# A change to a kernel

A Trainium2 kernel in Tile for eight cores. Each change is traced through the code before it is run; then its result is given, and at the end why.

## The inputs

From the reference program:

~~~python
D_MODEL = 2048
BATCH = 1
SEQ = 256
DEPTH = 2
N_MIXERS = 2
EPS = 1e-6
CONV_WIDTH = 4
SSD_EXPAND = 2
SSD_D_INNER = SSD_EXPAND * D_MODEL
SSD_HEAD_DIM = 64
SSD_HEADS = SSD_D_INNER // SSD_HEAD_DIM
SSD_GROUPS = 8
SSD_HEADS_PER_GROUP = SSD_HEADS // SSD_GROUPS
SSD_D_STATE = 128
SSD_CHUNK = 128
SSD_BC_WIDTH = SSD_GROUPS * SSD_D_STATE
SSD_CONV_DIM = SSD_D_INNER + 2 * SSD_BC_WIDTH
SSD_PROJ = SSD_D_INNER + SSD_CONV_DIM + SSD_HEADS
ML_D_INNER = 2 * D_MODEL
ML_HEADS = 8
ML_V_DIM = ML_D_INNER // ML_HEADS
ML_QK_DIM = ML_V_DIM // 2
ML_QK_WIDTH = 2 * ML_HEADS * ML_QK_DIM
ML_CHUNK = 64
ML_PROJ = ML_QK_WIDTH + 3 * ML_D_INNER + 2 * ML_HEADS
N_SSD = (DEPTH + 1) // 2
N_ML = DEPTH // 2
kernel_name = "hybrid_ssd_mlstm_adaln_trunk"
F32 = jnp.float32
~~~

The reference program's inputs, by name, type and shape, before any split over the cores:

~~~text
x: bfloat16 [1, 256, 2048]
c: bfloat16 [1, 2048]
norm_w: bfloat16 [2, 2048]
ada_w: bfloat16 [2, 2048, 6144]
ada_b: bfloat16 [2, 6144]
ssd_w_in: bfloat16 [1, 2048, 10304]
ssd_conv_w: bfloat16 [1, 4, 6144]
ssd_conv_b: bfloat16 [1, 6144]
ssd_dt_bias: bfloat16 [1, 64]
ssd_a_log: bfloat16 [1, 64]
ssd_d: bfloat16 [1, 64]
ssd_norm_w: bfloat16 [1, 4096]
ssd_w_out: bfloat16 [1, 4096, 2048]
ml_w_in: bfloat16 [1, 2048, 16400]
ml_conv_w: bfloat16 [1, 4, 4096]
ml_conv_b: bfloat16 [1, 4096]
ml_igate_b: bfloat16 [1, 8]
ml_fgate_b: bfloat16 [1, 8]
ml_norm_w: bfloat16 [1, 4096]
ml_w_out: bfloat16 [1, 4096, 2048]
final_norm_w: bfloat16 [2048]
~~~

## The kernel

This version passes the check below. Parts that the changes do not touch are left out, as marked.

~~~python
from concourse import mybir
import concourse.bass as bass
BF = mybir.dt.bfloat16
F32 = mybir.dt.float32
AF = mybir.ActivationFunctionType
ALU = mybir.AluOpType
AX = mybir.AxisListType
ALL = ("core_a", "core_b", "hbm")
GROUPS = [list(range(8))]
EPS = 1e-6
def input_shard_spec():
    return {
        "ssd_w_out": (None, ALL, None),
        "ml_w_out": (None, ALL, None),
        "ssd_norm_w": (None, ALL),
        "ml_norm_w": (None, ALL),
        "ssd_dt_bias": (None, ALL),
        "ssd_a_log": (None, ALL),
        "ssd_d": (None, ALL),
        "ml_igate_b": (None, ALL),
        "ml_fgate_b": (None, ALL),
    }
def kernel(tc, ins, outs):
# ... lines 24 to 32 left out
    with stack:
        cst = stack.enter_context(tc.sbuf_pool(name="cst", bufs=1))
        wp = stack.enter_context(tc.sbuf_pool(name="wp", bufs=12))
        psA = stack.enter_context(tc.psum_pool(name="psA", bufs=3))
        psM = stack.enter_context(tc.psum_pool(name="psM", bufs=2))
        psY = stack.enter_context(tc.psum_pool(name="psY", bufs=1))
        psS = stack.enter_context(tc.psum_pool(name="psS", bufs=2))
        def acc_t():
            return psA.tile([128, 4, 128], F32, name="acc")
        def mm_t():
            return psM.tile([128, 512], F32, name="mm")
        def sm_t():
            return psS.tile([128, 512], F32, name="sm")
        def wchunk():
            return wp.tile([128, 16, 256], BF, name="wch")
        def t_(shape, dt, name, tag=None):
            return cst.tile(shape, dt, name=name, tag=tag or name)
        def tt(out, a, b, op):
            return dve.tensor_tensor(out=out, in0=a, in1=b, op=op)
        def sts(out, a, s, op0, b, op1):
            return dve.scalar_tensor_tensor(out=out, in0=a, scalar=s, in1=b, op0=op0, op1=op1)
        ET = mybir.EngineType
        stack.enter_context(tc.manual_schedule(engines={ET.PE, ET.Activation, ET.DVE, ET.SP}))
        identf = t_([128, 128], F32, "identf")
# ... lines 57 to 59 left out
        onesb = t_([128, 128], BF, "onesb")
        dve.memset(onesb[:], 1.0)
        onesf = t_([128, 128], F32, "onesf")
# ... lines 63 to 65 left out
        tri = t_([128, 256], F32, "tri")
# ... lines 67 to 69 left out
        negm = t_([128, 128], BF, "negm")
# ... lines 71 to 73 left out
        i3 = t_([72, 8], BF, "i3")
# ... lines 75 to 79 left out
        a3 = t_([72, 256], BF, "a3")
# ... lines 81 to 90 left out
        def ada_bias(l):
            act.dma_start(out=rowsE[0:6, :],
                          in_=ab[l, :, ds(apid * 256, 256)].rearrange("s (j f) -> s j f", f=128))
        ada_bias(0)
        act.dma_start(out=rowsE[6:10, :], in_=ins["norm_w"][:, ds(apid * 256, 256)].rearrange("l (j f) -> l j f", f=128))
        brow = t_([1, 536], BF, "brow")
# ... lines 97 to 103 left out
        def load_ada(l, s, parts=4):
            w = wchunk()
            n = 16 // parts
            for h in range(parts):
                last = sp.dma_start(out=w[:, n * h:n * h + n, :],
                                    in_=ada[l][:, n * h:n * h + n, ds(pid * 256 + s * 2048, 256)])
            return w
# ... lines 111 to 117 left out
        pool.dma_start(out=brow[0:1, 24:536], in_=ins["ssd_conv_b"][0:1, ds(gpid * 512, 512)])
        pool.dma_start(out=rows[42:46, :], in_=ins["ssd_norm_w"].rearrange("l (j f) -> (l j) f", f=128))
        xo = t_([32, 2048], BF, "xo", "eBB")
        for h in range(2):
            pool.dma_start(out=xo[16 * h:16 * h + 16, :], in_=ins["x"][0, ds(gpid * 16 + 128 * h, 16), :])
        def dep(inst, on, sync, reason):
            nm = lambda x: getattr(x, "ins", x)
            tc.add_manual_dep(nm(inst), nm(on).name, mybir.DependencyInfo(
                mybir.DependencyClass.Sync if sync else mybir.DependencyClass.NoSync, mybir.DependencyReason.DATA), reason=reason)
        Wi = ins["ssd_w_in"][0].rearrange("(k p) c -> p k c", p=128)
        Wm = ins["ml_w_in"][0].rearrange("(k p) c -> p k c", p=128)
        w_dt = t_([128, 16, 8], BF, "w_dt")
        sp.dma_start(out=w_dt[:], in_=Wi[:, :, ds(pid * 8 + 10240, 8)])
        def load_cols(W, off, stride):
            w = wchunk()
            for h in range(4):
                lds.append(sp.dma_start(out=w[:, 4 * h:4 * h + 4, :], in_=W[:, 4 * h:4 * h + 4, ds(pid * stride + off, 256)]))
            return w
        lds = []
        w_x = [load_cols(Wi, 4096 + 256 * i, 512) for i in range(2)]
        ident = t_([128, 128], BF, "ident")
        dve.tensor_copy(ident[:], identf[:])
        tiny = t_([1, 2], F32, "tiny")
        def preload(f):
            act.activation(tiny[0:1, 0:1], nhalf[0:1, 0:1], f)
        cs = t_([16, 128], F32, "cs")
        act.activation(cs[:], crow[:], AF.Silu)
        ps = sm_t()
        pe.matmul(ps[:, 0:16], cs[:], identf[0:16, 0:16], start=True, stop=True)
        c2 = t_([128, 16, 2], BF, "c2")
        dve.tensor_copy(c2[:, :, 0], ps[:, 0:16])
        tt(c2[:, :, 1], ps[:, 0:16], c2[:, :, 0], ALU.subtract)
        def gemv(ps, off, w):
            for j in range(2):
                for k in range(16):
                    o = 2 * (off + j)
                    pe.matmul(ps[:, o:o + 2], w[:, k, j * 128:(j + 1) * 128], c2[:, k, :], start=(k == 0), stop=(k == 15))
        def exchange(dst, src, stream, **kw):
            with tc.collective(replica_groups=GROUPS, shared_outs=[dst], sems=1, stream=stream) as cc:
                inc = cc.remote_dma_broadcast_einops(dst, src, remote_sem=cc.sems[0], **kw)
                cc.wait_inc(cc.sems[0], inc, acquire=[dst])
                return cc.last_trigger
        def fold2(out, ps, n, bias):
            v = ps[:, 0:2 * n].rearrange("p (c two) -> p c two", two=2)
            tt(out, v[:, :, 0], bias, ALU.add)
            tt(out, out, v[:, :, 1], ALU.add)
        powx = []
        ssx = t_([128, 2], F32, "ssx")
        rx = t_([128, 2], F32, "rx")
        xTr = t_([128, 16, 256], BF, "xTr", "s2")
        xnT = [[t_([128, 8, 128], F32, "xnT%d%d" % (h, i), "n%d%d" % (h, i)) for i in range(2)] for h in range(2)]
        rbs = [t_([128, 128], F32, "rb%d" % h) for h in range(2)]
        def colscale(out, col, n=128):
            dg = t_([128, 128], F32, "dg")
            dve.tensor_scalar(out=dg[0:n, 0:n], in0=identf[0:n, 0:n], scalar1=col, scalar2=None, op0=ALU.mult)
            pe.matmul(out, onesf[0:n, :], dg[0:n, 0:n], start=True, stop=True)
        def x_square(h):
            junk = t_([128, 2048], BF, "junk", ("eAA", "eAB")[h])
            act.activation(junk[:], xt[h][:], AF.Square, accum_out=ssx[:, h:h + 1])
        def x_rstd(h):
            dve.tensor_scalar(out=ssx[:, h:h + 1], in0=ssx[:, h:h + 1], scalar1=1.0 / 2048, scalar2=EPS, op0=ALU.mult, op1=ALU.add)
            powx.append(pool.tensor_tensor(out=rx[:, h:h + 1], in0=ssx[:, h:h + 1], in1=nhalf[:], op=ALU.pow))
        def x_bcast(h):
            ps = sm_t()
            colscale(ps[:, 0:128], rx[:, h:h + 1])
            dve.tensor_copy(rbs[h][:], ps[:, 0:128])
        def x_tr(h, kk, eng):
            ps = mm_t()
            for k2 in range(4):
                k = 4 * kk + k2
                pe.matmul(ps[:, 128 * k2:128 * k2 + 128], xt[h][:, k * 128:k * 128 + 128], ident[:], start=True, stop=True)
            v = ps[:].rearrange("p (a b) -> p a b", a=4)
            o = xTr[:, 4 * kk:4 * kk + 4, 128 * h:128 * h + 128]
            if eng is act:
                act.copy(o, v)
            else:
                dve.tensor_copy(o, v)
        def x_norm(h, kks=range(4)):
            for kk in kks:
                tt(xnT[h][kk // 2][:, 4 * (kk % 2):4 * (kk % 2) + 4, :], xTr[:, 4 * kk:4 * kk + 4, 128 * h:128 * h + 128],
                   rbs[h][:].unsqueeze(1).to_broadcast([128, 4, 128]), ALU.mult)
        x_square(0)
        x_tr(0, 0, dve)
        x_tr(0, 1, dve)
        x_rstd(0)
        x_tr(0, 2, act)
        x_tr(0, 3, act)
        m0 = t_([128, 4], F32, "m0")
        M0 = t_([128, 8, 4], F32, "M0")
        ps = sm_t()
        pe.matmul(ps[:, 0:16], rowsE[:], ident[0:16, 0:16], start=True, stop=True)
        prm = t_([128, 16], F32, "prm")
        dve.tensor_copy(prm[:], ps[:, 0:16])
        psm = sm_t()
        gemv(psm, 2, w_sc0)
        gemv(psm, 0, w_sh0)
        fold2(m0[:], psm, 4, prm[:, 0:4])
        sts(m0[:, 2:4], m0[:, 2:4], 1.0, ALU.add, prm[:, 6:8], ALU.mult)
        trig0 = exchange(M0[:], m0[:], "m0", repeat="R p f -> S p R f")
        for p_ in powx:
            dep(trig0, p_, False, "token norms before the exchange")
        dep(lds[4], trig0, True, "loads behind the modulation exchange")
        x_bcast(0)
        x_square(1)
        x_rstd(1)
        x_norm(0)
        for b in range(3):
            dve.tensor_copy(i3[32 * b:32 * b + 8, :], ident[32 * b:32 * b + 8, 32 * b:32 * b + 8])
        sel8 = t_([8, 8, 16], BF, "sel8")
        dve.tensor_copy(sel8[:], ident[0:8, 0:8].unsqueeze(2).to_broadcast([8, 8, 16]))
        for kk in range(4):
            x_tr(1, kk, act)
        prsT = t_([128, 32], F32, "prs")
        prs = prsT[:]
        hb = t_([128, 24], F32, "hb")
        dgx = t_([128, 4, 4, 128], BF, "dgx", "dg_c")
        def prs_make():
            ps = sm_t()
            pe.matmul(ps[:, 0:32], rows[0:64, :], ident[0:64, 16:48], start=True, stop=True)
            pe.matmul(ps[:, 32:56], onesb[0:1, :], brow[0:1, 0:24], start=True, stop=True)
            dve.tensor_copy(prsT[:], ps[:, 0:32])
            dve.tensor_copy(hb[:], ps[:, 32:56])
        def dg_build(js, eng):
            return [eng.tensor_scalar(out=dgx[:, j, k, :], in0=ident[:], scalar1=prs[:, 4 * k + j:4 * k + j + 1], scalar2=None, op0=ALU.mult)
                    for j in js for k in range(4)]
        prs_make()
        for i_ in dg_build([0, 1, 2, 3], pool):
            dep(i_, powx[1], False, "token norms first")
        warm = psY.tile([128, 4, 128], F32, name="yps")
        def warm_up(n):
            for _ in range(n):
                pe.matmul(warm[:], ident[:], negm[:].unsqueeze(1).to_broadcast([128, 4, 128]), start=True, stop=True)
        warm_up(5)
        w_bc = wchunk()
        Wbc = Wi[:, :, 8192:10240].rearrange("p k (b c) -> p k b c", b=2)
        for hf in range(2):
            for b in range(2):
                sp.dma_start(out=w_bc[:, 8 * hf:8 * hf + 8, 128 * b:128 * b + 128], in_=Wbc[:, 8 * hf:8 * hf + 8, b, ds(pid * 128, 128)])
        w_z = [load_cols(Wi, 256 * i, 512) for i in range(2)]
        def load_wout(name):
            Wo = ins[name][0].rearrange("(k p) d -> p k d", p=128)
            res = []
            for i in range(2):
                w = wp.tile([128, 4, 1024], BF, name="wch")
                for h in range(4):
                    sp.dma_start(out=w[:, h, :], in_=Wo[:, h, 1024 * i:1024 * i + 1024])
                res.append(w)
            return res
        sp.dma_start(out=rows2[0:6, :], in_=ab[1, :, ds(pid * 256, 256)].rearrange("s (j f) -> s j f", f=128))
        for qk in range(2):
            sp.dma_start(out=rows2[6 + 8 * qk:14 + 8 * qk, :],
                           in_=ins["ml_conv_w"][0, :, ds(pid * 256 + 2048 * qk, 256)].rearrange("k (j f) -> k j f", f=128))
        mcb = ins["ml_conv_b"][0].rearrange("(q c) -> q c", q=2)
        sp.dma_start(out=rows2[22:26, :], in_=mcb[:, ds(pid * 256, 256)].rearrange("q (j f) -> q j f", f=128))
        sp.dma_start(out=rows2[26:30, :], in_=ins["ml_norm_w"].rearrange("l (j f) -> (l j) f", f=128))
        gbr = t_([1, 2], BF, "gbr")
        sp.dma_start(out=gbr[0:1, 0:1], in_=ins["ml_igate_b"][0:1, :])
        sp.dma_start(out=gbr[0:1, 1:2], in_=ins["ml_fgate_b"][0:1, :])
        w_o1 = load_wout("ssd_w_out")
        w_a1 = [load_ada(0, 2)] + [load_ada(1, s) for s in range(2)]
        iq = len(lds)
        w_q = load_cols(Wm, 0, 256)
        w_k = load_cols(Wm, 2048, 256)
        wgr = t_([128, 16, 16], BF, "wgr")
        sp.dma_start(out=wgr[:], in_=Wm[:, :, 16384:16400])
        w_v = [load_cols(Wm, 4096 + 256 * i, 512) for i in range(2)]
        w_og = [load_cols(Wm, 8192 + 256 * i, 512) for i in range(2)]
        w_mz = [load_cols(Wm, 12288 + 256 * i, 512) for i in range(2)]
        w_o2 = load_wout("ml_w_out")
        w_g1 = load_ada(1, 2)
        fnr = t_([8, 256], BF, "fnr")
        sp.dma_start(out=fnr[:], in_=ins["final_norm_w"].rearrange("(b f) -> b f", f=256))
        Abc = t_([128, 8], F32, "Abc")
        DI = t_([128, 8, 128], BF, "DI")
        def di_make():
            for h in range(8):
                dve.tensor_scalar(out=DI[:, h, :], in0=ident[:], scalar1=hb[:, 16 + h:17 + h], scalar2=None, op0=ALU.mult)
        xres = t_([128, 16, 32], BF, "xres")
        hT = [t_([128, 16, 128], BF, "hT_%d" % h, "hT%d" % h) for h in range(2)]
        def make_h(h, engs):
            for k in range(16):
                r, j = k // 2, k % 2
                o = hT[h][:, k, :]
                if engs[k % len(engs)] is act:
                    act.activation(o, xnT[h][k // 8][:, k % 8, :], AF.Identity, scale=M0[:, r, 2 + j:3 + j], bias=M0[:, r, j:j + 1])
                else:
                    dve.tensor_scalar(out=o, in0=xnT[h][k // 8][:, k % 8, :], scalar1=M0[:, r, 2 + j:3 + j],
                                      scalar2=M0[:, r, j:j + 1], op0=ALU.mult, op1=ALU.add)
        aW = t_([128, 16, 8], F32, "aW")
        aWb = t_([128, 2, 16, 8], BF, "aWb")
        sh2 = t_([128, 2, 16], BF, "sh2")
        tt(aW[:].rearrange("p (r j) c -> p r j c", j=2), w_dt[:].rearrange("p (r j) c -> p r j c", j=2),
           M0[:, :, 2:4].unsqueeze(3).to_broadcast([128, 8, 2, 8]), ALU.mult)
        dve.tensor_copy(aWb[:, 0], aW[:])
        tt(aWb[:, 1], aW[:], aWb[:, 0], ALU.subtract)
        dve.tensor_copy(sh2[:, 0, :].rearrange("p (r j) -> p r j", j=2), M0[:, :, 0:2])
        tt(sh2[:, 1, :].rearrange("p (r j) -> p r j", j=2), M0[:, :, 0:2], sh2[:, 0, :].rearrange("p (r j) -> p r j", j=2), ALU.subtract)
        make_h(0, [dve, dve, act])
        preload(AF.Softplus)
        def dt_mm():
            psd = sm_t()
            for t in range(2):
                for k in range(16):
                    for i in range(2):
                        pe.matmul(psd[:, 8 + 8 * t:16 + 8 * t], xTr[:, k, 128 * t:128 * t + 128], aWb[:, i, k, :],
                                  start=(k == 0 and i == 0), stop=(k == 15 and i == 1))
            for i in range(2):
                for k in range(16):
                    pe.matmul(psd[:, 0:8], sh2[:, i, k:k + 1].to_broadcast([128, 128]), w_dt[:, k, :],
                              start=(i == 0 and k == 0), stop=(i == 1 and k == 15))
            return psd
        dtb = t_([128, 8], F32, "dtb")
        dts = t_([128, 2, 8], F32, "dts")
        av = t_([128, 2, 8], F32, "av")
        nacs = t_([128, 2, 8], F32, "nacs")
        ares = t_([8, 2, 256], F32, "ares")
        amid = t_([8, 256], BF, "amid")
        def proj(w, h_of):
            ps = acc_t()
            for j in range(2):
                for k in range(16):
                    pe.matmul(ps[:, j, :], w[:, k, 128 * j:128 * j + 128], h_of(k), start=(k == 0), stop=(k == 15))
            return ps[:, 0:2, :]
        def h1(h):
            return lambda k: hT[h][:, k, :]
        bc = t_([128, 2, 256], BF, "bc")
        xs = t_([128, 2, 512], BF, "xs")
        xdt = t_([128, 2, 512], BF, "xdt")
        gTs = [t_([128, 4, 128], BF, "gT%d" % h) for h in range(2)]
        fbs = [t_([128, 128], F32, "fb%d" % h) for h in range(2)]
        Md = {}
        Ed = {}
        BLK = {"AA": (0, 0), "AB": (0, 1), "BB": (1, 1)}
        def dt_rest(psd):
            tt(dtb[:], psd[:, 0:8], hb[:, 0:8], ALU.add)
            for t in range(2):
                sts(dts[:, t, :], psd[:, 8 + 8 * t:16 + 8 * t], rx[:, t:t + 1], ALU.mult, dtb[:], ALU.add)
            act.activation(dts[:], dts[:], AF.Softplus)
            act.activation(Abc[:], hb[:, 8:16], AF.Exp)
        def av_make():
            sts(av[:], dts[:], -1.0, ALU.mult, Abc[:].unsqueeze(1).to_broadcast([128, 2, 8]), ALU.mult)
        def acs_mm():
            ps2 = sm_t()
            pe.matmul(ps2[0:8, 0:256], av[:, 0, :], tri[:], start=True, stop=False)
            pe.matmul(ps2[0:8, 128:256], av[:, 1, :], tri[:, 0:128], start=False, stop=True)
            ps = sm_t()
            pe.matmul(ps[:, 0:8], tri[:, 0:128], av[:, 0, :], start=True, stop=True)
            pe.matmul(ps[:, 8:16], tri[:, 0:128], av[:, 1, :], start=True, stop=False)
            pe.matmul(ps[:, 8:16], onesf[:], av[:, 0, :], start=False, stop=True)
            dve.tensor_copy(a3[0:8, :], ps2[0:8, 0:256])
            tt(ares[:, 0, :], ps2[0:8, 0:256], a3[0:8, :], ALU.subtract)
            dve.tensor_copy(amid[:], ares[:, 0, :])
            dve.tensor_copy(a3[32:40, :], ares[:, 0, :])
            tt(ares[:, 1, :], ares[:, 0, :], amid[:], ALU.subtract)
            dve.tensor_copy(a3[64:72, :], ares[:, 1, :])
            dve.tensor_scalar(out=nacs[:], in0=ps[:, 0:16].rearrange("p (t h) -> p t h", t=2), scalar1=-1.0,
                              scalar2=None, op0=ALU.mult)
        def e_blk(nm):
            sb, tb = BLK[nm]
            E_ = t_([128, 8, 128], F32, "E" + nm, "e" + nm)
            for q in range(2):
                ps = mm_t()
                for i in range(4):
                    h = 4 * q + i
                    pe.matmul(ps[:, 128 * i:128 * i + 128], i3[:, h:h + 1].to_broadcast([72, 128]), a3[:, 128 * tb:128 * tb + 128],
                              start=(i == 0), stop=(i == 3 and sb != tb), skip_group_check=True)
                if sb == tb:
                    pe.matmul(ps[:].rearrange("p (a b) -> p a b", a=4), ident[:], negm[:].unsqueeze(1).to_broadcast([128, 4, 128]),
                              start=False, stop=True, skip_group_check=True)
                for i in range(4):
                    h = 4 * q + i
                    act.activation(E_[:, h, :], ps[:, 128 * i:128 * i + 128], AF.Exp, bias=nacs[:, sb, h:h + 1])
            Ed[nm] = E_
        def xres_make():
            ps = mm_t()
            for k in range(16):
                pe.matmul(ps[:, 32 * k:32 * k + 32], xo[:, 128 * k:128 * k + 128], ident[0:32, 0:32], start=True, stop=True)
            act.copy(xres[:].rearrange("p a b -> p (a b)"), ps[:])
        def rms_col(pcol, extra=None):
            col = t_([128, 1], F32, "rcol")
            if extra is None:
                dve.tensor_scalar(out=col[:], in0=pcol, scalar1=1.0 / 512, scalar2=EPS, op0=ALU.mult, op1=ALU.add)
            else:
                sts(col[:], pcol, 1.0 / 512, ALU.mult, extra, ALU.add)
            pool.tensor_tensor(out=col[:], in0=col[:], in1=nhalf[:], op=ALU.pow)
            return col
        def conv(out, src, t0, w, b):
            dve.tensor_scalar(out=out[0], in0=src[0][:, t0:t0 + 128], scalar1=w[0][0], scalar2=b[0], op0=ALU.mult, op1=ALU.add)
            dve.tensor_scalar(out=out[1], in0=src[1][:, t0:t0 + 128], scalar1=w[1][0], scalar2=b[1], op0=ALU.mult, op1=ALU.add)
            for k in range(1, 4):
                for i in range(2):
                    sts(out[i], src[i][:, t0 + k:t0 + k + 128], w[i][k], ALU.mult, out[i], ALU.add)
        def s_x(i, h):
            ps = proj(w_x[i], h1(h))
            act.copy(xpre[:, 2 * i:2 * i + 2, 3 + 128 * h:131 + 128 * h], ps)
        def s_xconv(h):
            t0 = 128 * h
            pc = mm_t()
            pe.matmul(pc[:], onesb[0:1, :], brow[0:1, 24:536], start=True, stop=False, skip_group_check=True)
            for j in range(4):
                for k in range(4):
                    pe.matmul(pc[:, 128 * j:128 * j + 128], xpre[:, j, t0 + k:t0 + k + 128], dgx[:, j, k, :],
                              start=False, stop=(j == 3 and k == 3), skip_group_check=True)
            act.activation(xs[:, h, :], pc[:], AF.Silu)
        def s_xdt(h):
            tt(xdt[:, h, :].rearrange("p (h c) -> p h c", h=8), xs[:, h, :].rearrange("p (h c) -> p h c", h=8),
               dts[:, h, :].unsqueeze(2).to_broadcast([128, 8, 64]), ALU.mult)
        def s_bc(h):
            t0 = 128 * h
            ps = proj(w_bc, h1(h))
            act.copy(xpre[:, 4:6, 3 + t0:131 + t0], ps)
        def s_bcconv(h):
            t0 = 128 * h
            cv = t_([128, 2, 128], F32, "cvb")
            conv([cv[:, b, :] for b in range(2)], [xpre[:, 4 + b] for b in range(2)], t0,
                 [[prs[:, 16 + 4 * b + k:17 + 4 * b + k] for k in range(4)] for b in range(2)], [prs[:, 24 + b:25 + b] for b in range(2)])
            act.activation(bc[:, :, t0:t0 + 128], cv[:], AF.Silu)
        def s_cb(h):
            t0 = 128 * h
            for nm in (["AA"] if h == 0 else ["AB", "BB"]):
                sb = BLK[nm][0]
                pc = mm_t()
                pe.matmul(pc[:, 0:128], bc[:, 0, 128 * sb:128 * sb + 128], bc[:, 1, t0:t0 + 128], start=True, stop=True)
                cb = t_([128, 128], F32, "cb" + nm)
                dve.tensor_copy(cb[:], pc[:, 0:128])
                M = t_([128, 8, 128], BF, "M" + nm)
                for q in range(2):
                    tt(M[:, 4 * q:4 * q + 4, :], Ed[nm][:, 4 * q:4 * q + 4, :], cb[:].unsqueeze(1).to_broadcast([128, 4, 128]), ALU.mult)
                Md[nm] = M
        st = {}
        def s_y(h):
            yps = psY.tile([128, 4, 128], F32, name="yps")
            st["y"] = yps
            for j in range(4):
                for hh in range(2):
                    hd = 2 * j + hh
                    o = yps[64 * hh:64 * hh + 64, j, :]
                    c = slice(64 * hd, 64 * hd + 64)
                    pe.matmul(o, xs[:, h, c], DI[:, hd, :], start=True, stop=False, skip_group_check=True)
                    if h == 0:
                        pe.matmul(o, xdt[:, 0, c], Md["AA"][:, hd, :], start=False, stop=True, skip_group_check=True)
                    else:
                        pe.matmul(o, xdt[:, 0, c], Md["AB"][:, hd, :], start=False, stop=False, skip_group_check=True)
                        pe.matmul(o, xdt[:, 1, c], Md["BB"][:, hd, :], start=False, stop=True, skip_group_check=True)
        def s_z(i, h):
            st["z%d%d" % (i, h)] = proj(w_z[i], h1(h))
        def s_gate(i, h):
            if i == 0:
                st["sz"] = t_([128, 4, 128], F32, "sz")
                st["sq"] = t_([128, 4, 128], BF, "sq")
                st["pss"] = sm_t()
            sz, sq, pss, yps = st["sz"], st["sq"], st["pss"], st["y"]
            s = slice(2 * i, 2 * i + 2)
            act.activation(sz[:, s, :], st["z%d%d" % (i, h)], AF.Silu)
            tt(sz[:, s, :], yps[:, s, :], sz[:, s, :], ALU.mult)
            act.activation(sq[:, s, :], sz[:, s, :], AF.Square)
            tt(gTs[h][:, s, :], sz[:, s, :], prs[:, 26 + 2 * i:28 + 2 * i].unsqueeze(2).to_broadcast([128, 2, 128]), ALU.mult)
        def s_ss(i):
            for j in range(2 * i, 2 * i + 2):
                pe.matmul(st["pss"][:, 0:1], st["sq"][:, j, :], onesb[:, 0:1], start=(j == 0), stop=(j == 3))
        def fscale(fb, extra=None):
            col = rms_col(st["pss"][:, 0:1], extra)
            dg = t_([128, 128], F32, "dg")
            dve.tensor_scalar(out=dg[:], in0=identf[:], scalar1=col[:], scalar2=None, op0=ALU.mult)
            return dg
        def fbcast(fb, dg):
            pb = sm_t()
            pe.matmul(pb[:, 0:128], onesf[:], dg[:], start=True, stop=True)
            dve.tensor_copy(fb[:], pb[:, 0:128])
        obfs = {}
        def o_mm(w_o, y, kk):
            ps = acc_t()
            for k2 in range(4):
                k = 4 * kk + k2
                w = w_o[k // 8]
                c = (k % 8) * 128
                for j in range(4):
                    pe.matmul(ps[:, k2, :], w[:, j, c:c + 128], y[:, j, :], start=(j == 0), stop=(j == 3))
            return ps
        def o_ev(ps, fb, kk):
            if kk == 0:
                st["obf"] = t_([128, 8, 16, 16], BF, "obf", "n00")
            tt(st["obf"][:, :, 4 * kk:4 * kk + 4, :].rearrange("p s k t -> p k s t"),
               ps[:].rearrange("p k (s t) -> p k s t", s=8),
               fb[:].rearrange("p (s t) -> p s t", s=8).unsqueeze(1).to_broadcast([128, 4, 8, 16]), ALU.mult)
        def o_send(tag):
            rcv = t_([128, 8, 256], BF, "rcv", "n01")
            exchange(rcv[:], st["obf"][:].rearrange("p s k t -> p s (k t)"), tag, rearrange="R p S f -> S p R f")
            return rcv
        def o_sum(rcv, tag, on_pe):
            if not on_pe:
                sm = t_([128, 256], F32, "psum_" + tag, "rsum")
                dve.tensor_reduce(out=sm[:], in_=rcv[:].rearrange("p r f -> p f r"), axis=AX.X, op=ALU.add)
                return sm[:]
            ps = mm_t()
            for r in range(8):
                pe.matmul(ps[:, 0:256], ident[:], rcv[:, r, :], start=(r == 0), stop=(r == 7))
            return ps[:, 0:256]
        mg = t_([128, 2], F32, "mg")
        MG = t_([128, 8, 2], F32, "MG")
# ... lines 518 to 524 left out
        def v4(ap):
            return ap.rearrange("p (r j) t -> p r j t", r=8)
        def v3(ap):
            return ap.rearrange("p a b -> p (a b)")
        def mf(M):
            return M.unsqueeze(3).to_broadcast([128, 8, 2, 16])
        def prm2_make():
            ps = sm_t()
            pe.matmul(ps[:, 0:32], rows2[:], ident[0:64, 0:32], start=True, stop=True)
            p2 = t_([128, 32], F32, "prm2")
            dve.tensor_copy(p2[:], ps[:, 0:32])
            return p2
        def mod_gate0():
            ps = sm_t()
            gemv(ps, 0, w_a1[0])
            fold2(mg[:], ps, 2, prm[:, 4:6])
            exchange(MG[:], mg[:], "mg", repeat="R p f -> S p R f")
        def mod_1(i):
            if i == 0:
                st["pm"] = sm_t()
            gemv(st["pm"], 2 * i, w_a1[1 + i])
            if i == 1:
                fold2(m1[:], st["pm"], 4, prm2[:, 0:4])
                sts(m1[:, 2:4], m1[:, 2:4], 1.0, ALU.add, prm[:, 8:10], ALU.mult)
                tr = exchange(M1[:], m1[:], "m1", repeat="R p f -> S p R f")
                dep(lds[iq], tr, True, "loads behind the exchange")
        def b_x1(h, P1):
            X = x1[h]
            tt(v4(X[:]), P1.rearrange("p (r j t) -> p r j t", r=8, j=2), mf(MG[:]), ALU.mult)
            tt(X[:], X[:], xres[:, :, 16 * h:16 * h + 16], ALU.add)
            sqo = t_([128, 16, 16], BF, "sqo")
            act.activation(sqo[:], X[:], AF.Square)
            st["sqo"] = sqo
        def b_ss():
            pss = sm_t()
            for k in range(16):
                pe.matmul(pss[0:16, 0:1], st["sqo"][:, k, :], onesb[:, 0:1], start=(k == 0), stop=(k == 15))
            col = t_([16, 1], F32, "col16")
            dve.tensor_scalar(out=col[:], in0=pss[0:16, 0:1], scalar1=1.0 / 2048, scalar2=EPS, op0=ALU.mult, op1=ALU.add)
            pool.tensor_tensor(out=col[:], in0=col[:], in1=nhalf[0:16, :], op=ALU.pow)
            st["col"] = col
        def b_h2(h):
            xa = t_([128, 16, 16], F32, "xa")
            pb = sm_t()
            colscale(pb[:, 0:16], st["col"][:], 16)
            tt(xa[:], x1[h][:], pb[:, 0:16].unsqueeze(1).to_broadcast([128, 16, 16]), ALU.mult)
            hown = t_([128, 16, 16], BF, "hown")
            tt(v4(xa[:]), v4(xa[:]), mf(M1[:, :, 2:4]), ALU.mult)
            tt(v4(hown[:]), v4(xa[:]), mf(M1[:, :, 0:2]), ALU.add)
            tr = exchange(hT2[:, h], v3(hown[:]), "h2%d" % h, repeat="R p f -> S p R f")
            if h == 0:
                dep(lds[iq + 4], tr, True, "loads behind the exchange")
            for k in range(0, 16, 2):
                pool.tensor_copy(hT2n[:, k:k + 2, 128 * h:128 * h + 128].rearrange("p k (r t) -> p k r t", r=8),
                                 hT2[:, h, :, 16 * k:16 * k + 32].rearrange("p r (k t) -> p k r t", k=2))
        s_x(0, 0)
        psd = dt_mm()
        x_bcast(1)
        x_norm(1)
        dt_rest(psd)
        s_x(1, 0)
        make_h(1, [dve, dve, act])
        xres_make()
        av_make()
        s_x(0, 1)
        acs_mm()
        s_bc(0)
        e_blk("AA")
        e_blk("AB")
        di_make()
        s_x(1, 1)
        e_blk("BB")
        preload(AF.Silu)
        s_bcconv(0)
        s_xconv(0)
        s_xdt(0)
        s_z(0, 0)
        s_cb(0)
        s_z(1, 0)
        s_y(0)
        s_gate(0, 0)
        s_gate(1, 0)
        s_bc(1)
        s_ss(0)
        s_ss(1)
        dg = fscale(fbs[0])
        s_bcconv(1)
        s_xconv(1)
        s_xdt(1)
        p0 = o_mm(w_o1, gTs[0], 0)
        fbcast(fbs[0], dg)
        for kk in range(4):
            o_ev(p0, fbs[0], kk)
            if kk < 3:
                p0 = o_mm(w_o1, gTs[0], kk + 1)
        rcvA = o_send("x1a")
        s_cb(1)
# ... lines 622 to 632 left out
        dg = fscale(fbs[1])
        P1A = o_sum(rcvA, "x1a", False)
        b_x1(0, P1A)
        p0 = o_mm(w_o1, gTs[1], 0)
# ... lines 637 to 650 left out
        gb = t_([128, 2], F32, "gb")
        ps = sm_t()
        pe.matmul(ps[:, 0:2], onesb[0:1, :], gbr[0:1, :], start=True, stop=True)
        dve.tensor_copy(gb[:], ps[:, 0:2])
        dve.tensor_scalar(out=gb[:, 1:2], in0=gb[:, 1:2], scalar1=-1.0, scalar2=None, op0=ALU.mult)
        gcol = t_([128, 2, 2], F32, "gcol")
        uc = t_([128, 2], F32, "uc")
# ... lines 658 to 660 left out
        EE = {nm: t_([128, 128], F32, "EE" + nm) for nm in BLK}
        PP = {nm: t_([128, 128], BF, "PP" + nm) for nm in BLK}
# ... lines 663 to 670 left out
        def h2(h):
            return lambda k: hT2[:, h, :, 16 * k:16 * k + 16]
        def nms(h):
            return ["AA"] if h == 0 else ["AB", "BB"]
        def m_qk(i, h):
            t0 = 128 * h
            ps = proj((w_q, w_k)[i], h2(h))
            act.copy(qpre[:, 2 * i:2 * i + 2, 3 + t0:131 + t0], ps)
        def m_gates(h):
            t0 = 128 * h
            pg = sm_t()
            for k in range(16):
                pe.matmul(pg[:, 0:2], hT2n[:, k, t0:t0 + 128], wg[:, k, :], start=(k == 0), stop=(k == 15))
            dve.tensor_scalar(out=gcol[:, h, 0:1], in0=pg[:, 0:1], scalar1=gb[:, 0:1], scalar2=None, op0=ALU.add)
            act.activation(gcol[:, h, 1:2], pg[:, 1:2], AF.Softplus, scale=-1.0, bias=gb[:, 1:2])
        def m_scan(h):
            pr = sm_t()
            pe.matmul(pr[0:1, 0:128], gcol[:, h, 1:2], tri[:, 0:128], start=True, stop=False)
            if h:
                pe.matmul(pr[0:1, 0:128], gcol[:, 0, 1:2], onesf[:], start=False, stop=False)
            pe.matmul(pr[0:1, 0:128], gcol[:, h, 0:1], identf[:], start=False, stop=True)
            pe.matmul(pr[0:1, 128:256], gcol[:, h, 1:2], tri[:, 0:128], start=True, stop=(h == 0))
            if h:
                pe.matmul(pr[0:1, 128:256], gcol[:, 0, 1:2], onesf[:], start=False, stop=True)
# ... lines 695 to 703 left out
        def m_E(h):
            pE = sm_t()
            for i, nm in enumerate(nms(h)):
                diag = BLK[nm][0] == BLK[nm][1]
                o = pE[:, 128 * i:128 * i + 128]
                pe.matmul(o, onesf[0:1, :], nMt[:, h, :], start=True, stop=not diag, skip_group_check=True)
                if diag:
                    pe.matmul(o, ident[:], negm[:], start=False, stop=True, skip_group_check=True)
            pe.matmul(pE[:, 256:257], nFM[:, h, :], onesf[0:1, 0:1], start=True, stop=True)
            for i, nm in enumerate(nms(h)):
                act.activation(EE[nm][:], pE[:, 128 * i:128 * i + 128], AF.Exp, bias=uc[:, BLK[nm][0]:BLK[nm][0] + 1])
            act.activation(em[:, h:h + 1], pE[:, 256:257], AF.Exp)
        def m_conv(h, ii):
            t0 = 128 * h
            if ii[0] == 0:
                st["cv"] = t_([128, 4, 128], F32, "cvq")
            col = lambda i, k: prm2[:, 6 + 8 * (i // 2) + 2 * k + i % 2:7 + 8 * (i // 2) + 2 * k + i % 2]
            conv([st["cv"][:, i, :] for i in ii], [qpre[:, i] for i in ii], t0,
                 [[col(i, k) for k in range(4)] for i in ii], [prm2[:, 22 + i:23 + i] for i in ii])
        def m_silu(h):
            t0 = 128 * h
            act.activation(qkT[:, :, t0:t0 + 128], st["cv"][:], AF.Silu)
        def m_S(h):
            t0 = 128 * h
            pS = mm_t()
            for i, nm in enumerate(nms(h)):
                sb = BLK[nm][0]
                for j in range(2):
                    pe.matmul(pS[:, 128 * i:128 * i + 128], qkT[:, 2 + j, 128 * sb:128 * sb + 128], qkT[:, j, t0:t0 + 128],
                              start=(j == 0), stop=(j == 1))
            for i, nm in enumerate(nms(h)):
                sts(PP[nm][:], pS[:, 128 * i:128 * i + 128], 1.0 / 16, ALU.mult, EE[nm][:], ALU.mult)
        def m_v(i, h):
            t0 = 128 * h
            ps = acc_t()
            for k in range(16):
                pe.matmul(ps[:, 0:2, :].rearrange("p a b -> p (a b)"), hT2n[:, k, t0:t0 + 128], w_v[i][:, k, :], start=(k == 0), stop=(k == 15))
            act.mul(vb[:, h, 256 * i:256 * i + 256], ps[:, 0:2, :].rearrange("p a b -> p (a b)"), 0.5)
        def m_num(h):
# ... lines 743 to 746 left out
            nps = psY.tile([128, 4, 128], F32, name="yps")
# ... lines 748 to 757 left out
        def m_om(i, h):
            st["o%d%d" % (i, h)] = proj(w_og[i], h2(h))
        def m_o(i, h):
            if i == 0:
                st["og"] = t_([128, 4, 128], F32, "og", "sz")
                st["gn%d" % h] = t_([128, 4, 128], F32, "gn%d" % h, ("MBB", "eAB")[h])
                st["sq"] = t_([128, 4, 128], BF, "sq")
                st["pss"] = sm_t()
            og, gn, sq = st["og"], st["gn%d" % h], st["sq"]
            s = slice(2 * i, 2 * i + 2)
            act.activation(og[:, s, :], st["o%d%d" % (i, h)], AF.Tanh, scale=0.5)
            sts(v3(og[:, s, :]), v3(og[:, s, :]), 1.0, ALU.add, v3(st["n"][:, s, :]), ALU.mult)
            act.activation(sq[:, s, :], og[:, s, :], AF.Square)
            tt(gn[:, s, :], og[:, s, :], prm2[:, 26 + 2 * i:28 + 2 * i].unsqueeze(2).to_broadcast([128, 2, 128]), ALU.mult)
        def m_z(i, h):
            if i == 0:
                st["szm"] = t_([128, 4, 128], F32, "szm", "eAA")
            s = slice(2 * i, 2 * i + 2)
            ps = proj(w_mz[i], h2(h))
            act.activation(st["szm"][:, s, :], ps, AF.Silu)
            tt(yTs[h][:, s, :], st["gn%d" % h][:, s, :], st["szm"][:, s, :], ALU.mult)
        def mod_2():
            ps = sm_t()
            gemv(ps, 0, w_g1)
            fold2(m2[:], ps, 2, prm2[:, 4:6])
            exchange(M2[:], m2[:], "m2", repeat="R p f -> S p R f")
# ... lines 784 to 786 left out
        def f_x2(h, P2):
            X = t_([128, 16, 16], F32, "x2", "eBB")
# ... lines 789 to 815 left out
        def f_send(h):
            exchange(fin[h][:], st["fo"][:], "fin%d" % h, repeat="R p f -> S p R f")
        def f_out(h):
            for b in range(8):
                (sp if b % 2 == 0 else act).dma_start(out=ov[h, b], in_=fin[h][16 * b:16 * b + 16, :, :])
# ... lines 821 to 861 left out
        for kk in range(4):
# ... lines 863 to 870 left out
        ps = sm_t()
# ... lines 872 to 884 left out
        for kk in range(1, 4):
# ... lines 886 to 895 left out
~~~

## The check

Each version is built for the chip and then run in the instruction-level simulator with its race detector on. The run must end, and the outputs must be finite and agree with the reference within bounds. A version can fail by a data race, a semaphore race, a deadlock, NaN or inf, wrong values, a read of memory that it has not written, or a refusal by the build. The simulator fills memory that was never written with NaN and refuses most reads of bytes that still belong to an earlier tile. Tile gives a tile its slot at its first write; tiles of one tag take their slots in the order in which the code first writes them, while other ready work may be reordered; a deadlock over slots is found when the kernel is built.

## Change 1, to the kernel above

~~~diff
--- before.py
+++ after.py
@@ -210,33 +210,38 @@
         dve.tensor_copy(prm[:], ps[:, 0:16])
         psm = sm_t()
         gemv(psm, 2, w_sc0)
+        x_bcast(0)
         gemv(psm, 0, w_sh0)
+        x_norm(0, [0, 1])
         fold2(m0[:], psm, 4, prm[:, 0:4])
         sts(m0[:, 2:4], m0[:, 2:4], 1.0, ALU.add, prm[:, 6:8], ALU.mult)
         trig0 = exchange(M0[:], m0[:], "m0", repeat="R p f -> S p R f")
         for p_ in powx:
             dep(trig0, p_, False, "token norms before the exchange")
-        dep(lds[4], trig0, True, "loads behind the modulation exchange")
-        x_bcast(0)
+        dep(lds[2], trig0, True, "loads behind the modulation exchange")
         x_square(1)
         x_rstd(1)
-        x_norm(0)
+        x_norm(0, [2, 3])
         for b in range(3):
             dve.tensor_copy(i3[32 * b:32 * b + 8, :], ident[32 * b:32 * b + 8, 32 * b:32 * b + 8])
         sel8 = t_([8, 8, 16], BF, "sel8")
         dve.tensor_copy(sel8[:], ident[0:8, 0:8].unsqueeze(2).to_broadcast([8, 8, 16]))
-        for kk in range(4):
+        for kk in range(2):
             x_tr(1, kk, act)
         prsT = t_([128, 32], F32, "prs")
         prs = prsT[:]
-        hb = t_([128, 24], F32, "hb")
+        hb = t_([128, 8], F32, "hb")
+        hcol = t_([8, 2], F32, "hcol")
         dgx = t_([128, 4, 4, 128], BF, "dgx", "dg_c")
         def prs_make():
             ps = sm_t()
             pe.matmul(ps[:, 0:32], rows[0:64, :], ident[0:64, 16:48], start=True, stop=True)
-            pe.matmul(ps[:, 32:56], onesb[0:1, :], brow[0:1, 0:24], start=True, stop=True)
+            pe.matmul(ps[:, 32:40], onesb[0:1, :], brow[0:1, 16:24], start=True, stop=True)
+            for i in range(2):
+                pe.matmul(ps[0:8, 40 + i:41 + i], brow[0:1, 8 * i:8 * i + 8], onesb[0:1, 0:1], start=True, stop=True)
             dve.tensor_copy(prsT[:], ps[:, 0:32])
-            dve.tensor_copy(hb[:], ps[:, 32:56])
+            dve.tensor_copy(hb[:], ps[:, 32:40])
+            dve.tensor_copy(hcol[:], ps[0:8, 40:42])
         def dg_build(js, eng):
             return [eng.tensor_scalar(out=dgx[:, j, k, :], in0=ident[:], scalar1=prs[:, 4 * k + j:4 * k + j + 1], scalar2=None, op0=ALU.mult)
                     for j in js for k in range(4)]
@@ -247,7 +252,7 @@
         def warm_up(n):
             for _ in range(n):
                 pe.matmul(warm[:], ident[:], negm[:].unsqueeze(1).to_broadcast([128, 4, 128]), start=True, stop=True)
-        warm_up(5)
+        warm_up(4)
         w_bc = wchunk()
         Wbc = Wi[:, :, 8192:10240].rearrange("p k (b c) -> p k b c", b=2)
         for hf in range(2):
@@ -287,51 +292,57 @@
         w_g1 = load_ada(1, 2)
         fnr = t_([8, 256], BF, "fnr")
         sp.dma_start(out=fnr[:], in_=ins["final_norm_w"].rearrange("(b f) -> b f", f=256))
-        Abc = t_([128, 8], F32, "Abc")
+        Acol = t_([8, 1], F32, "Acol")
         DI = t_([128, 8, 128], BF, "DI")
         def di_make():
             for h in range(8):
-                dve.tensor_scalar(out=DI[:, h, :], in0=ident[:], scalar1=hb[:, 16 + h:17 + h], scalar2=None, op0=ALU.mult)
+                dve.tensor_scalar(out=DI[:, h, :], in0=ident[:], scalar1=hb[:, h:h + 1], scalar2=None, op0=ALU.mult)
         xres = t_([128, 16, 32], BF, "xres")
         hT = [t_([128, 16, 128], BF, "hT_%d" % h, "hT%d" % h) for h in range(2)]
         def make_h(h, engs):
             for k in range(16):
+                eng = engs[k % len(engs)]
                 r, j = k // 2, k % 2
                 o = hT[h][:, k, :]
-                if engs[k % len(engs)] is act:
+                if eng is act:
                     act.activation(o, xnT[h][k // 8][:, k % 8, :], AF.Identity, scale=M0[:, r, 2 + j:3 + j], bias=M0[:, r, j:j + 1])
                 else:
-                    dve.tensor_scalar(out=o, in0=xnT[h][k // 8][:, k % 8, :], scalar1=M0[:, r, 2 + j:3 + j],
+                    eng.tensor_scalar(out=o, in0=xnT[h][k // 8][:, k % 8, :], scalar1=M0[:, r, 2 + j:3 + j],
                                       scalar2=M0[:, r, j:j + 1], op0=ALU.mult, op1=ALU.add)
-        aW = t_([128, 16, 8], F32, "aW")
-        aWb = t_([128, 2, 16, 8], BF, "aWb")
-        sh2 = t_([128, 2, 16], BF, "sh2")
+        aW = t_([128, 16, 8], F32, "aW", "sqo")
+        aWb = t_([128, 16, 40], BF, "aWb", "xdt")
+        sh2 = t_([128, 16, 2], BF, "sh2")
         tt(aW[:].rearrange("p (r j) c -> p r j c", j=2), w_dt[:].rearrange("p (r j) c -> p r j c", j=2),
            M0[:, :, 2:4].unsqueeze(3).to_broadcast([128, 8, 2, 8]), ALU.mult)
-        dve.tensor_copy(aWb[:, 0], aW[:])
-        tt(aWb[:, 1], aW[:], aWb[:, 0], ALU.subtract)
-        dve.tensor_copy(sh2[:, 0, :].rearrange("p (r j) -> p r j", j=2), M0[:, :, 0:2])
-        tt(sh2[:, 1, :].rearrange("p (r j) -> p r j", j=2), M0[:, :, 0:2], sh2[:, 0, :].rearrange("p (r j) -> p r j", j=2), ALU.subtract)
-        make_h(0, [dve, dve, act])
+        HE = [dve, act, dve, act, dve, dve, act, dve, pool, act, dve, pool, dve, act, dve, pool]
+        make_h(0, HE)
+        dve.memset(aWb[:], 0.0)
+        dve.tensor_copy(aWb[:, :, 0:8], aW[:])
+        tt(aWb[:, :, 32:40], aW[:], aWb[:, :, 0:8], ALU.subtract)
+        dve.tensor_copy(sh2[:, :, 0].rearrange("p (r j) -> p r j", j=2), M0[:, :, 0:2])
+        tt(sh2[:, :, 1].rearrange("p (r j) -> p r j", j=2), M0[:, :, 0:2], sh2[:, :, 0].rearrange("p (r j) -> p r j", j=2), ALU.subtract)
         preload(AF.Softplus)
         def dt_mm():
             psd = sm_t()
-            for t in range(2):
-                for k in range(16):
-                    for i in range(2):
-                        pe.matmul(psd[:, 8 + 8 * t:16 + 8 * t], xTr[:, k, 128 * t:128 * t + 128], aWb[:, i, k, :],
-                                  start=(k == 0 and i == 0), stop=(k == 15 and i == 1))
-            for i in range(2):
-                for k in range(16):
-                    pe.matmul(psd[:, 0:8], sh2[:, i, k:k + 1].to_broadcast([128, 128]), w_dt[:, k, :],
-                              start=(i == 0 and k == 0), stop=(i == 1 and k == 15))
-            return psd
-        dtb = t_([128, 8], F32, "dtb")
+            psc = sm_t()
+            for k in range(16):
+                pe.matmul(psd[0:40, 0:256], aWb[:, k, :], xTr[:, k, :], start=(k == 0), stop=(k == 15))
+            for k in range(16):
+                pe.matmul(psc[0:8, 0:2], w_dt[:, k, :], sh2[:, k, :], start=(k == 0), stop=(k == 15))
+            return psd, psc
+        dtc = t_([8, 1], F32, "dtc")
+        dlo = t_([8, 256], F32, "dlo", "rsum")
+        dtr = t_([8, 256], F32, "dtr", "cvb")
+        avr = t_([8, 256], F32, "avr", "x1_0")
+        acs = t_([8, 256], F32, "acs", "x1_1")
+        ones8 = t_([8, 256], F32, "ones8", "xa")
+        dve.memset(ones8[:], 1.0)
+        negi = t_([8, 8], F32, "negi")
+        dve.tensor_scalar(out=negi[:], in0=identf[0:8, 0:8], scalar1=-1.0, scalar2=None, op0=ALU.mult)
         dts = t_([128, 2, 8], F32, "dts")
-        av = t_([128, 2, 8], F32, "av")
-        nacs = t_([128, 2, 8], F32, "nacs")
-        ares = t_([8, 2, 256], F32, "ares")
         amid = t_([8, 256], BF, "amid")
+        ares = t_([8, 2, 256], F32, "ares", "cvq")
+        na3 = t_([72, 256], BF, "na3", "xb")
         def proj(w, h_of):
             ps = acc_t()
             for j in range(2):
@@ -348,45 +359,46 @@
         Md = {}
         Ed = {}
         BLK = {"AA": (0, 0), "AB": (0, 1), "BB": (1, 1)}
-        def dt_rest(psd):
-            tt(dtb[:], psd[:, 0:8], hb[:, 0:8], ALU.add)
+        def dt_rest(psd, psc):
+            act.copy(dlo[:], psd[32:40, 0:256])
+            tt(dtc[:], psc[0:8, 0:1], hcol[:, 0:1], ALU.add)
+            tt(dtc[:], psc[0:8, 1:2], dtc[:], ALU.add)
+            tt(dlo[:], psd[0:8, 0:256], dlo[:], ALU.add)
             for t in range(2):
-                sts(dts[:, t, :], psd[:, 8 + 8 * t:16 + 8 * t], rx[:, t:t + 1], ALU.mult, dtb[:], ALU.add)
-            act.activation(dts[:], dts[:], AF.Softplus)
-            act.activation(Abc[:], hb[:, 8:16], AF.Exp)
+                tt(dlo[:, 128 * t:128 * t + 128], dlo[:, 128 * t:128 * t + 128], rbs[t][0:8, :], ALU.mult)
+            act.activation(dtr[:], dlo[:], AF.Softplus, bias=dtc[:])
+            act.activation(Acol[:], hcol[:, 1:2], AF.Exp)
         def av_make():
-            sts(av[:], dts[:], -1.0, ALU.mult, Abc[:].unsqueeze(1).to_broadcast([128, 2, 8]), ALU.mult)
-        def acs_mm():
-            ps2 = sm_t()
-            pe.matmul(ps2[0:8, 0:256], av[:, 0, :], tri[:], start=True, stop=False)
-            pe.matmul(ps2[0:8, 128:256], av[:, 1, :], tri[:, 0:128], start=False, stop=True)
-            ps = sm_t()
-            pe.matmul(ps[:, 0:8], tri[:, 0:128], av[:, 0, :], start=True, stop=True)
-            pe.matmul(ps[:, 8:16], tri[:, 0:128], av[:, 1, :], start=True, stop=False)
-            pe.matmul(ps[:, 8:16], onesf[:], av[:, 0, :], start=False, stop=True)
-            dve.tensor_copy(a3[0:8, :], ps2[0:8, 0:256])
-            tt(ares[:, 0, :], ps2[0:8, 0:256], a3[0:8, :], ALU.subtract)
+            dve.tensor_scalar(out=avr[:], in0=dtr[:], scalar1=Acol[:], scalar2=-1.0, op0=ALU.mult, op1=ALU.mult)
+            dve.tensor_tensor_scan(out=acs[:], data0=ones8[:], data1=avr[:], initial=0.0, op0=ALU.mult, op1=ALU.add)
+            dve.tensor_copy(a3[0:8, :], acs[:])
+            tt(ares[:, 0, :], acs[:], a3[0:8, :], ALU.subtract)
             dve.tensor_copy(amid[:], ares[:, 0, :])
             dve.tensor_copy(a3[32:40, :], ares[:, 0, :])
             tt(ares[:, 1, :], ares[:, 0, :], amid[:], ALU.subtract)
             dve.tensor_copy(a3[64:72, :], ares[:, 1, :])
-            dve.tensor_scalar(out=nacs[:], in0=ps[:, 0:16].rearrange("p (t h) -> p t h", t=2), scalar1=-1.0,
-                              scalar2=None, op0=ALU.mult)
+            dve.tensor_scalar(out=na3[:], in0=a3[:], scalar1=-1.0, scalar2=None, op0=ALU.mult)
+        def dts_make():
+            ps = sm_t()
+            for t in range(2):
+                pe.matmul(ps[:, 8 * t:8 * t + 8], dtr[:, 128 * t:128 * t + 128], identf[0:8, 0:8], start=True, stop=True)
+            dve.tensor_copy(dts[:], ps[:, 0:16].rearrange("p (t h) -> p t h", t=2))
         def e_blk(nm):
             sb, tb = BLK[nm]
             E_ = t_([128, 8, 128], F32, "E" + nm, "e" + nm)
             for q in range(2):
                 ps = mm_t()
+                v = ps[:].rearrange("p (a b) -> p a b", a=4)
+                pe.matmul(v, na3[:, 128 * sb:128 * sb + 128], i3[:, 4 * q:4 * q + 4].unsqueeze(2).to_broadcast([72, 4, 128]),
+                          start=True, stop=False, skip_group_check=True)
                 for i in range(4):
                     h = 4 * q + i
-                    pe.matmul(ps[:, 128 * i:128 * i + 128], i3[:, h:h + 1].to_broadcast([72, 128]), a3[:, 128 * tb:128 * tb + 128],
-                              start=(i == 0), stop=(i == 3 and sb != tb), skip_group_check=True)
+                    pe.matmul(v[:, i, :], i3[:, h:h + 1].to_broadcast([72, 128]), a3[:, 128 * tb:128 * tb + 128],
+                              start=False, stop=(i == 3 and sb != tb), skip_group_check=True)
                 if sb == tb:
-                    pe.matmul(ps[:].rearrange("p (a b) -> p a b", a=4), ident[:], negm[:].unsqueeze(1).to_broadcast([128, 4, 128]),
+                    pe.matmul(v, ident[:], negm[:].unsqueeze(1).to_broadcast([128, 4, 128]),
                               start=False, stop=True, skip_group_check=True)
-                for i in range(4):
-                    h = 4 * q + i
-                    act.activation(E_[:, h, :], ps[:, 128 * i:128 * i + 128], AF.Exp, bias=nacs[:, sb, h:h + 1])
+                act.activation(E_[:, 4 * q:4 * q + 4, :], v, AF.Exp)
             Ed[nm] = E_
         def xres_make():
             ps = mm_t()
@@ -578,24 +590,26 @@
                 pool.tensor_copy(hT2n[:, k:k + 2, 128 * h:128 * h + 128].rearrange("p k (r t) -> p k r t", r=8),
                                  hT2[:, h, :, 16 * k:16 * k + 32].rearrange("p r (k t) -> p k r t", k=2))
         s_x(0, 0)
-        psd = dt_mm()
+        for kk in range(2, 4):
+            x_tr(1, kk, act)
         x_bcast(1)
+        psd, psc = dt_mm()
         x_norm(1)
-        dt_rest(psd)
+        dt_rest(psd, psc)
         s_x(1, 0)
-        make_h(1, [dve, dve, act])
-        xres_make()
+        make_h(1, HE)
         av_make()
         s_x(0, 1)
-        acs_mm()
+        e_blk("AA")
         s_bc(0)
-        e_blk("AA")
+        dts_make()
         e_blk("AB")
-        di_make()
+        e_blk("BB")
         s_x(1, 1)
-        e_blk("BB")
+        xres_make()
         preload(AF.Silu)
         s_bcconv(0)
+        di_make()
         s_xconv(0)
         s_xdt(0)
         s_z(0, 0)
~~~

### Trace

1. Hunks in order.
 - Setup: `x_bcast(0)` and half of `x_norm(0)` move up among the gemvs (tags "dg", `sm`, "n00"). The Sync dependency moves from `lds[4]` to `lds[2]`. `x_tr(1, …)` is split 2+2.
 - `hb` shrinks to [128,8]; `hcol` [8,2] is new, from columns 40:42 of the `prs_make` bank.
 - `warm_up(4)` replaces 5.
 - `Abc` becomes `Acol`; `make_h` gains `pool` through `HE`.
 - `aW` takes tag "sqo", and `aWb` [128,16,40] takes "xdt". `dt_mm` transposes its product into `psd[0:40,0:256]` and adds `psc`.
 - `dlo`, `dtr`, `avr`, `acs`, `ones8`, `ares` and `na3` take tags "rsum", "cvb", "x1_0", "x1_1", "xa", "cvq" and "xb". `negi` is new.
 - `dt_rest`, `av_make` (now a scan) and `e_blk` are rewritten; `dts_make` is new.
 - The main sequence is reordered: `dt_mm` moves after the rest of `x_tr(1)`; `xres_make()` moves below `e_blk("BB")` and `s_x(1, 1)`; `di_make()` moves later.

2. Early `x_bcast(0)`. Do the two `sm` slots suffice? The order is the `prm` bank, `psm`, then the bank of `x_bcast(0)`. The third needs the `prm` bank, which `dve.tensor_copy(prm[:], ps[:, 0:16])` frees earlier in DVE order. The PE product waits for `dg`, which waits for the pool pow, which waits for `x_rstd(0)`, earlier on DVE. No cycle. `x_norm(0, [0, 1])` reads `xTr` columns from `x_tr(0, 0/1)` and `rbs[0]`, all written by then.

3. `dep(lds[2], trig0, True, …)`. `lds[0..3]` fill `w_x[0]`, so its third part now waits for the exchange. The exchange needs `m0`, made from `w_sc0`, `w_sh0` and `prm`, and none of these uses `w_x`. Where `w_sc0` and `w_sh0` are loaded is left out, but the passing sequence already used them before any `w_x` read. No printed edge leads from `trig0` back to `lds[2]`.

4. `hcol`. lhsT `brow[0:1, 8*i:8*i+8]` is [1,8] and rhs is [1,1], so the output is [8,1] at `ps[0:8, 40+i]`. Each product is a single group with start=True. The Trainium skill's PSUM page says a starting matmul clears bits and not data, so the finished columns 0:40 survive. Index 0 is the bias and 1 the log of A, matching the old `hb[:, 0:8]` and `hb[:, 8:16]`; `brow[16:24]` is D, now `hb[:, h]`. Consistent.

5. `dt_mm`. `aWb` is zeroed by the memset, then 0:8 and 32:40 are written. For k = 0, 7, 15 the lhsT is [128,40] and the rhs [128,256], so output rows 0:8 are the high part and 32:40 the low part. `xTr[:, k, :]` needs all of `x_tr(1)`; kk = 2, 3 now stand before it. `psd` and `psc` hold both `sm` slots until `dt_rest`; `x_norm(1)`, `s_x(1, 0)`, `make_h(1, HE)` and `av_make` take none, and `dts_make` comes after `dt_rest`. `act.copy(dlo[:], psd[32:40, 0:256])` starts on a quadrant boundary. The following `tt` has one PSUM input and one SBUF input, as the PSUM page requires.

6. The mathematics of `e_blk`. `acs` is a running sum over 256 of −A·dt per head. The block sums −acs[s] by way of `na3` and +acs[t] by way of `a3`, three bf16 parts each; the old code took the first as bias `nacs`. In each bank only the first full-width matmul has start=True, so the per-head ones accumulate on it. Sign and shapes agree.

7. Shared tags that are visible. `dtr` ("cvb") is last read by `dts_make`, before `s_bcconv(0)` writes `cvb`. `aWb` ("xdt") is last read by `dt_mm`, before `s_xdt(0)`. `aW` ("sqo") and `dlo` ("rsum") end long before `b_x1` and `o_sum`. `ones8` ("xa") ends at the scan, before `b_h2`. `ares` ("cvq") ends in `av_make`, before `m_conv`. For "xb" and the two x1 tags the other users are left out.

8. The reordered sequence. Who else holds tag "eBB"? In this part of the sequence, `xo = t_([32, 2048], BF, "xo", "eBB")`, loaded by DMA near the top, and `E_ = t_([128, 8, 128], F32, "E" + nm, "e" + nm)`, which for "BB" is also "eBB". `cst` has bufs=1, so there is one slot. `xo` is read in `xres_make`: `pe.matmul(ps[:, 32 * k:32 * k + 32], xo[:, 128 * k:128 * k + 128], …)`. Before, `xres_make()` stood ahead of `e_blk("AA")`, so `xo` was finished when EBB was first written. Now the order is `e_blk("BB")`, `s_x(1, 1)`, `xres_make()`.

9. Does the first write of EBB have to wait for that read? A tile is released only after all its accessors, and those of `xo` include the 16 matmuls of `xres_make`. So ACT's `act.activation(E_[:, 0:4, :], v, AF.Exp)` for "BB" waits on PE's `xres_make`.

10. Can PE reach those matmuls meanwhile? `mm_t` has two slots. AA q0/q1 and AB q0/q1 pass through, freed by their ACT exponentials. BB q0 and q1 then take both slots. `s_x(1, 1)` takes an `acc` slot (three in all), so PE may pass it. `xres_make` then asks `mm_t()` for a slot, which must be BB q0's, and only the ACT exponential of BB q0 frees it. That exponential waits for the "eBB" slot, held by `xo`, which waits for `xres_make`. The cycle closes.

11. Could reordering break it? `manual_schedule` names PE, Activation, DVE and SP, so PE and ACT keep the written order: the exponentials for BB precede `act.copy(xres…)` on ACT, and the BB matmuls precede the `xo` matmuls on PE. Pool is not in the cycle.

12. Remaining places. `negi` is written and never read. The `HE` pool operations touch SBUF only (`xnT`, `hT`, `M0`), legal for GpSimd. `di_make` still precedes `s_y(0)`, and `dts_make` precedes `s_xdt(0)`. None of these adds a fault.

13. Weighing. The only fault found is the reuse of "eBB" ahead of the last read of `xo`, and it holds on every schedule because both queues are fixed. It should be met while slots are assigned, before any value or race is examined. A deadlock over slots is the forecast.

Verdict before the run: it deadlocks (chance of passing: 3 in 100).

### Result

The version deadlocked.

~~~text
concourse.bass_interp.DeadlockException: Deadlock detected!
Tile rcv_1542 (needed by I-1544, InstRemoteDMABroadcastHostgenTriggerAnt from kernel.py::156) is waiting for a slot of tag 'n01' of pool 'cst' (bufs=1); all of that tag's slots are held by rcv_1170.
Tile EBB_812 (needed by I-820, InstActivation from kernel.py::401) is waiting for a slot of tag 'eBB' of pool 'cst' (bufs=1); all of that tag's slots are held by xo_180.
Tile mm_863 (needed by I-864, InstMatmult from kernel.py::406) is waiting for a slot of tag 'mm' (without tag= or offset=, a tile's tag is its name) of pool 'psM' (bufs=2); all of that tag's slots are held by mm_813, mm_821.
If the tiles on a line above must be live at the same time, raise bufs= for their tag or give some of them another tag.
Core 0, ins I-433, InstDMACopy from kernel.py::134 deadlocked waiting for instruction I-1409, InstRemoteDMABroadcastHostgenTriggerAnt from kernel.py::157 to complete in instruction I-433
Core 0, ins I-434, InstDMACopy from kernel.py::134 deadlocked waiting for instruction I-433, InstDMACopy from kernel.py::134 to start in instruction I-434
Core 0, ins I-435, InstDMACopy from kernel.py::134 deadlocked waiting for instruction I-434, InstDMACopy from kernel.py::134 to start in instruction I-435
Core 0, ins I-438, InstDMACopy from kernel.py::134 deadlocked waiting for instruction I-1513, InstRemoteDMABroadcastHostgenTriggerAnt from kernel.py::157 to complete in instruction I-438
Core 0, ins I-440, InstDMACopy from kernel.py::134 deadlocked waiting for instruction I-433
~~~

## Trying a fix

Steps 8 to 10 found this fault: `EBB_812` is the exponential's tile, `xo_180` holds "eBB", and `mm_863` is the bank of `xres_make()` behind `mm_813` and `mm_821`. The `rcv_1542` line and the stalled loads follow from it. `xres_make()` must precede `e_blk("BB")`.

~~~diff
--- before.py
+++ after.py
@@ -605,7 +605,7 @@
         dts_make()
         e_blk("AB")
+        xres_make()
         e_blk("BB")
         s_x(1, 1)
-        xres_make()
         preload(AF.Silu)
         s_bcconv(0)
~~~

The 16 reads of `xo` now stand on PE before the BB products. Their `mm` bank needs only the AB exponentials, earlier on ACT, and `act.copy` frees it before the BB exponentials, so no edge runs backwards. The copy still precedes `b_x1`, the reader of `xres`. The remaining risk is a value, race or tag fault that the deadlock hid, chiefly in the rewritten dt path or the left-out users of "xb" and the x1 tags. Chance of passing: 87 in 100.

The patched version passed the check.

The run confirms that the cycle is gone and that the deadlock hid no other fault the check finds; the patched version was not run on a chip. The patch cures the fault, giving up only the late place of `xres_make()`. "`xres_make()` must precede `e_blk("BB")`" holds only while `xo` and EBB share the slot: a tag of its own for `xo` is another place to mend, its space untested.

## Why change 1 failed

A tile's slot passes to the next tile of its tag only after the last reader of the earlier one, so that reader must not need anything that the next tile's writer alone can free. The code gives the single slot and the fixed queues, and the message names the holders. Before the change `xres_make()` stood ahead of every `e_blk`, which kept the shared tag safe.

On a chip. The build stops while the instructions are being ordered, so no program exists and nothing reaches a chip.

The trace in hindsight. The forecast of the trace was right. Steps 8 to 10 decided it, and step 11 supplied the fixed order of PE and Activation.

Step 3 rested on the left-out loads of `w_sc0` and `w_sh0`, and step 7 left open the other users of "xb", "x1_0" and "x1_1". The patched version keeps these lines, so its run settles them for the simulator only. It showed no second fault.

To carry over. When a call is moved past the first write of a tile that takes over its input's slot, check that the input's last reader can still run before that write: it must need nothing, a PSUM slot included, that only that write's instruction, or one behind it on a queue of fixed order, can give or free.
